# A change to a kernel

A Trainium2 kernel in Tile for eight cores. Each change is traced through the code before it is run; then its result is given, and at the end why.

## The inputs

From the reference program:

~~~python
D_MODEL = 2048
BATCH = 1
SEQ = 512
DEPTH = 1
RW_HEADS = 16
RW_HEAD = 64
RW_DIM = RW_HEADS * RW_HEAD
DECAY_LORA = 96
ICLR_LORA = 96
GATE_LORA = 256
GN_EPS = 64e-5
ATT_HEADS = 16
ATT_KV_HEADS = 4
ATT_GROUP = ATT_HEADS // ATT_KV_HEADS
ATT_HEAD = 64
ATT_Q_DIM = ATT_HEADS * ATT_HEAD
ATT_KV_DIM = ATT_KV_HEADS * ATT_HEAD
WINDOW = 128
BLOCK = 128
D_FF = 5632
CONV_W = 3
RMS_EPS = 1e-6
NEG_BIG = -1e30
RW_SHIFT_COLS = 3 * RW_DIM + DECAY_LORA + ICLR_LORA + GATE_LORA
ATT_COLS = ATT_Q_DIM + 2 * ATT_KV_DIM
GATE_COLS = 2 * D_MODEL
IN_COLS = RW_SHIFT_COLS + ATT_COLS + GATE_COLS
kernel_name = "hybrid_rwkv7_swa_gated_convffn"
_drawn_inputs = setup_float32
def setup_float32(seed: int = 0) -> dict:
    key = jax.random.key(0)
    ks = jax.random.split(key, 26)
    f32 = jnp.float32
    L = DEPTH
    nrm = lambda k, shape, s: jax.random.normal(k, shape, f32) * s
    return {
        "x": nrm(ks[0], (BATCH, SEQ, D_MODEL), 1.0),
        "norm1_g": 1.0 + nrm(ks[1], (L, D_MODEL), 0.02),
        "w_in": nrm(ks[2], (L, D_MODEL, IN_COLS), D_MODEL ** -0.5),
        "rw_mu": jax.random.uniform(ks[3], (L, RW_SHIFT_COLS), f32),
        "rw_w0": jax.random.uniform(ks[4], (L, RW_DIM), f32, -6.0, -1.0),
        "rw_w2": nrm(ks[5], (L, DECAY_LORA, RW_DIM), 0.1 * DECAY_LORA ** -0.5),
        "rw_a0": nrm(ks[6], (L, RW_DIM), 0.5),
        "rw_a2": nrm(ks[7], (L, ICLR_LORA, RW_DIM), ICLR_LORA ** -0.5),
        "rw_g2": nrm(ks[8], (L, GATE_LORA, RW_DIM), GATE_LORA ** -0.5),
        "rw_k_k": 0.85 + nrm(ks[9], (L, RW_DIM), 0.02),
        "rw_k_a": 1.0 + nrm(ks[10], (L, RW_DIM), 0.02),
        "rw_r_k": nrm(ks[11], (L, RW_HEADS, RW_HEAD), 0.1),
        "rw_gn_w": 1.0 + nrm(ks[12], (L, RW_DIM), 0.02),
        "rw_gn_b": nrm(ks[13], (L, RW_DIM), 0.02),
        "q_norm_g": 1.0 + nrm(ks[14], (L, ATT_HEAD), 0.02),
        "k_norm_g": 1.0 + nrm(ks[15], (L, ATT_HEAD), 0.02),
        "attn_sinks": nrm(ks[16], (L, ATT_HEADS), 0.5),
        "w_branch": nrm(ks[17], (L, RW_DIM + ATT_Q_DIM, D_MODEL), RW_DIM ** -0.5),
        "w_out": nrm(ks[18], (L, D_MODEL, D_MODEL), D_MODEL ** -0.5),
        "norm2_g": 1.0 + nrm(ks[19], (L, D_MODEL), 0.02),
        "w_up": nrm(ks[20], (L, D_MODEL, 2 * D_FF), D_MODEL ** -0.5),
        "conv_w": nrm(ks[21], (L, CONV_W, 2 * D_FF), CONV_W ** -0.5),
        "conv_b": nrm(ks[22], (L, 2 * D_FF), 0.02),
        "w_down": nrm(ks[23], (L, D_FF, D_MODEL), D_FF ** -0.5),
    }
def setup_float32(seed=0):
    import zlib
    import numpy as np
    out = dict(_drawn_inputs(seed))
    spreads = {}
    factors = {'norm1_g': 4.031,
     'rw_w2': 64.0,
     'rw_k_k': 200.0,
     'rw_k_a': 8.0,
     'rw_gn_w': 200.0,
     'rw_gn_b': 200.0,
     'q_norm_g': 200.0,
     'k_norm_g': 200.0,
     'attn_sinks': 31.4,
     'norm2_g': 32.272,
     'conv_b': 32.296}
    for name, (base, spread) in spreads.items():
        noise = np.random.default_rng([zlib.crc32(name.encode()), seed]).standard_normal(out[name].shape)
        drawn = base * np.exp(spread * noise) if base else spread * noise
        out[name] = __import__('jax').numpy.asarray(drawn.astype(out[name].dtype))
    for name, factor in factors.items():
        out[name] = (out[name] * factor).astype(out[name].dtype)
    return out
def setup_inputs():
    return {k: jnp.asarray(v).astype(jnp.bfloat16) for k, v in setup_float32(0).items()}
~~~

## The kernel

This version passes the check below. Parts that the changes do not touch are left out, as marked.

~~~python
import math
import numpy as np
import ml_dtypes
import concourse.bass as bass
from concourse import mybir
BF = mybir.dt.bfloat16
F32 = mybir.dt.float32
ALU = mybir.AluOpType
ACT = mybir.ActivationFunctionType
AX = mybir.AxisListType
G8 = [list(range(8))]
CORES = ("core_a", "core_b", "hbm")
NEG = -1e30
T = 512
HT = 256
LN_C = -0.5 * math.exp(-0.5)
def input_shard_spec():
    last2 = (None, CORES)
    last3 = (None, None, CORES)
    mid3 = (None, CORES, None)
    return {
        "w_branch": last3, "w_out": last3, "w_down": last3,
        "rw_w0": last2, "rw_a0": last2, "rw_k_k": last2, "rw_k_a": last2,
        "rw_gn_w": last2, "rw_gn_b": last2, "rw_r_k": mid3,
        "rw_w2": last3, "rw_a2": last3, "rw_g2": last3,
        "attn_sinks": last2, "norm2_g": last2,
    }
def _consts():
    p = np.arange(128)
    same = (p[:, None] // 64) == (p[None, :] // 64)
    eye = np.eye(128)
    strict_t = (same & (p[:, None] < p[None, :])).astype(float)
    incl_t = (same & (p[:, None] <= p[None, :])).astype(float)
    strict = strict_t.T
    blk = same.astype(float)
    cb = np.concatenate(
        [eye, strict_t, incl_t, strict_t, incl_t, strict, blk, blk / 64.0, eye - blk / 64.0, np.ones((128, 128)), blk[:, [0, 64]]],
        axis=1,
    ).astype(ml_dtypes.bfloat16)
    d = (128 + p[:, None] - np.arange(256)[None, :]).astype(np.float32)
    ok = (d >= 0) & (d < 128)
    slopes = np.exp2(-8.0 * np.arange(1, 17, dtype=np.float32) / 16).astype(np.float32)
    al = np.where(ok[None], -slopes[:, None, None] * d[None], np.float32(NEG)).astype(np.float32)
    al = al.reshape(8, 2, 128, 256).transpose(0, 2, 1, 3).reshape(8 * 128, 512).copy()
    return cb, al, eye.astype(np.float32)
def kernel(tc, ins, outs):
    nc = tc.nc
    V, S, P, TE, SY = nc.vector, nc.scalar, nc.gpsimd, nc.tensor, nc.sync
    pid = SY.partition_id()
    kvh = pid // 2
    cb_np, al_np, eye_np = _consts()
    cb_d = nc.inline_tensor(cb_np, name="constbf")
    al_d = nc.inline_tensor(al_np, name="alibi")
    ey_d = nc.inline_tensor(eye_np, name="eyef")
    win = ins["w_in"][0].rearrange("(k p) c -> p k c", p=128)
    wup = ins["w_up"][0].rearrange("(k p) c -> p k c", p=128)
    with (
        tc.sbuf_pool(name="keep", bufs=1) as kp,
        tc.psum_pool(name="mm", bufs=3) as pmm,
        tc.psum_pool(name="rw", bufs=3) as prw,
        tc.psum_pool(name="at", bufs=2) as pat,
        tc.manual_schedule(engines={mybir.EngineType.SP}),
    ):
        bp_cm = tc.sbuf_pool(name="big", bufs=1)
        bp = bp_cm.__enter__()
        def big(shape, dt, name, kb):
            return bp.tile(list(shape), dt, name=name, tag=name, offset=int(kb * 1024))
        def mmt(shape=(128, 512), dt=F32):
            return pmm.tile(list(shape), dt, tag="mm", name="mmps")
        def rwt(shape=(128, 512), dt=F32):
            return prw.tile(list(shape), dt, tag="rw", name="rwps")
        def att_t(shape=(128, 512), dt=F32):
            return pat.tile(list(shape), dt, tag="at", name="atps")
        cb = kp.tile([128, 10 * 128 + 2], BF, name="cb")
        cbs = lambda i, n=1: cb[:, i * 128:(i + n) * 128]
        ident_t = kp.tile([128, 128], BF, name="ident")
        ident = ident_t[:]
        mask4, masklow, blk, blk64, center, ones, hsel = (
            cbs(1, 4), cbs(5), cbs(6), cbs(7), cbs(8), cbs(9), cb[:, 10 * 128:10 * 128 + 2])
        eyef = kp.tile([128, 128], F32, name="eyef")
        vg = kp.tile([16, 128], BF, name="vg")
        va = kp.tile([16, 128], BF, name="va")
        vm = kp.tile([4, 128], BF, name="vm")
        V.memset(vm[:], 0.0)
        xs = big([128, 4, 2048], BF, "xs", 48)
        xr = ins["x"][0].rearrange("(t p) d -> p t d", p=128)
        w_l = big([128, 16, 56], BF, "w_l", 88)
        w_r = big([128, 16, 128], BF, "w_r", 94)
        w_k = big([128, 16, 128], BF, "w_k", 90)
        w_v = big([128, 16, 128], BF, "w_v", 98)
        w_q = big([128, 16, 128], BF, "w_q", 80)
        w_kv = big([128, 16, 128], BF, "w_kv", 84)
        lw2 = kp.tile([56, 2, 128], BF, name="lw2")
        la2 = kp.tile([56, 3, 128], BF, name="la2")
        lg2 = kp.tile([56, 5, 128], BF, name="lg2")
# ... lines 96 to 98 left out
        alb = kp.tile([128, 2, 256], F32, name="alb")
        snk = kp.tile([128, 2], BF, name="snk")
        xo = kp.tile([128, 4, 256], BF, name="xo")
        vb = kp.tile([44, 128], BF, name="vb")
        w_b = big([128, 16, 256], BF, "w_b", 24)
        w_o = big([128, 16, 256], BF, "w_o", 32)
        w_u0 = big([128, 8, 2, 704], BF, "w_u0", 114)
        SY.dma_start(out=ident, in_=cb_d[:, 0:128])
        SY.dma_start(out=vg[:], in_=ins["norm1_g"][0].rearrange("(k p) -> k p", p=128))
        SY.dma_start(out=xs[:, 0, :], in_=xr[:, 0, :])
# ... lines 109 to 115 left out
        SY.dma_start(out=w_r[:], in_=win[:, :, bass.ds(pid * 128, 128)])
        SY.dma_start(out=cb[:, 128:], in_=cb_d[:, 128:])
        SY.dma_start(out=lw2[:, 0, :], in_=w2[0:56, :])
        SY.dma_start(out=lw2[0:40, 1, :], in_=w2[56:96, :])
# ... lines 120 to 161 left out
        vcol = kp.tile([128, 32], F32, name="vcol")
        vgp = att_t((128, 16), BF)
        TE.transpose(vgp[:], vg[:], ident[0:16, 0:16])
        V.tensor_copy(vcol[:, 0:16], vgp[:])
        g1 = lambda k: vcol[:, k:k + 1]
        rmask = kp.tile([128, HT], F32, name="rmask")
        P.memset(rmask[:], 1.0)
        P.memset(rmask[:].rearrange("p (c t) -> p c t", t=64)[:, :, 0:1], 0.0)
        hT = big([128, 16, T], BF, "hT", 64)
        rstd = kp.tile([128, T], F32, name="rstd")
        ssq = kp.tile([128, 4], F32, name="ssq")
        junk = big([128, 2048], BF, "junk", 106)
        mhalf = kp.tile([128, 8], F32, name="mhalf")
        V.memset(mhalf[:], -0.5)
        half = kp.tile([128, 1], F32, name="half")
        V.memset(half[:], 0.5)
        lnc = kp.tile([128, 1], F32, name="lnc")
        V.memset(lnc[:], LN_C)
        def rsq_bcast(src, n, scale, add, name, alloc=rwt):
            s = kp.tile([128, 8], F32, name="rsq", tag="rsq" + name, bufs=1)
            sv = s[:, 0:2 * n]
            V.tensor_scalar(sv, src, scale, add, op0=ALU.mult, op1=ALU.add)
            P.tensor_tensor(sv, sv, mhalf[:, 0:2 * n], op=ALU.pow)
            X = kp.tile([128, (n + 1) // 2, 2, 128], F32, name="rsx", tag="rsx" + name[0], bufs=1)
            w = 128 // min(n, 2)
            for i in range(0, n, 2):
                c = min(n, 2)
                V.tensor_copy(X[:, i // 2].rearrange("p j (d t) -> p j d t", t=w),
                              sv.rearrange("p (j n) -> p j n", n=n)[:, :, i:i + c].unsqueeze(3).to_broadcast([128, 2, c, w]))
            outp = []
            for i in range(0, n, 2):
                ps = alloc((128, 2, 128))
                for j in range(2):
                    TE.transpose(ps[:, j, :], X[:, i // 2, j, :], eyef[:])
                outp.append(ps[:].rearrange("p j t -> p (j t)"))
            return outp
        def xprep(h):
            for k4 in range(4):
                ps = att_t((128, 4, HT), BF)
                for kk in range(4):
                    for j in range(2):
                        TE.transpose(ps[:, kk, j * 128:(j + 1) * 128],
                                     xs[:, 2 * h + j, (4 * k4 + kk) * 128:(4 * k4 + kk + 1) * 128], ident)
                d = hT[:, 4 * k4:4 * k4 + 4, h * HT:(h + 1) * HT]
                if k4 % 2 == 0:
                    V.tensor_tensor(d, ps[:], vcol[:, 4 * k4:4 * k4 + 4].unsqueeze(2).to_broadcast([128, 4, HT]), op=ALU.mult)
                else:
                    for kk in range(4):
                        k = 4 * k4 + kk
# ... lines 211 to 214 left out
            (ps,) = rsq_bcast(ssq[:, 2 * h:2 * h + 2], 1, 1.0 / 2048, 1e-6, "x", att_t)
            S.copy(rstd[:, h * HT:(h + 1) * HT], ps)
        xprep(0)
        mu_r, mu_k, mu_v, _, w0, a0, k_k, k_a, gn_w, gn_b, r_k = [vcol[:, 16 + i:17 + i] for i in range(11)]
        mu_l = vcol[0:56, 19:20]
        n2g = lambda a: vcol[:, 27 + a:28 + a]
        kgain = vcol[:, 30:31]
        vx = kp.tile([128, 12], F32, name="vx")
        om_r, om_k, om_v, om_l = vx[:, 0:1], vx[:, 1:2], vx[:, 2:3], vx[0:56, 3:4]
        w0h, a0h, omka, qgain = vx[:, 4:5], vx[:, 5:6], vx[:, 6:7], vx[:, 7:8]
        vps = att_t((128, 4), BF)
        TE.transpose(vps[:], vm[:], ident[0:4, 0:4])
        V.tensor_copy(vcol[:, 16:20], vps[:])
        V.tensor_scalar(vx[:, 0:4], vcol[:, 16:20], -1.0, 1.0, op0=ALU.mult, op1=ALU.add)
        def vectors():
            vps = att_t((128, 11), BF)
            TE.transpose(vps[:], va[0:11, :], ident[0:11, 0:11])
            V.tensor_copy(vcol[:, 20:31], vps[:])
            V.tensor_scalar(vx[:, 4:6], vcol[:, 20:22], 0.5, None, op0=ALU.mult)
            V.tensor_scalar(vx[:, 6:7], k_a, -1.0, 1.0, op0=ALU.mult, op1=ALU.add)
            V.tensor_scalar(vx[:, 7:8], vcol[:, 29:30], 0.125, None, op0=ALU.mult)
        def zmm(w, h, m=128, off=0):
            ps = mmt((128, HT))
            for k in range(16):
                TE.matmul(ps[0:m, :], w[:, k, off:off + m], hT[:, k, h * HT:(h + 1) * HT], start=k == 0, stop=k == 15)
            return ps
        zlast = kp.tile([128, 5], F32, name="zlast")
        V.memset(zlast[:], 0.0)
        hs = lambda h: slice(h * HT, (h + 1) * HT)
        zshift = {n: [kp.tile([128, HT], F32 if n == "k" else BF, name=f"zs_{n}{h}") for h in range(2)] for n in "rkvl"}
        def zrw(n, w, h, mu, om, m=128):
            ps = zmm(w, h, m)
            z = kp.tile([128, 1 + HT], F32, name="zb", tag="zb", bufs=2)
            i = "rkvl".index(n)
            V.tensor_copy(z[0:m, 0:1], zlast[0:m, i if h else 4:(i if h else 4) + 1])
            V.tensor_tensor(z[0:m, 1:1 + HT], ps[0:m, :], rstd[0:m, hs(h)], op=ALU.mult)
            t = kp.tile([128, HT], F32, name="zt", tag="zt", bufs=2)
            S.activation(t[0:m, :], z[0:m, 1:1 + HT], ACT.Copy, scale=om)
            V.scalar_tensor_tensor(zshift[n][h][0:m, :], z[0:m, 0:HT], mu, t[0:m, :], op0=ALU.mult, op1=ALU.add)
            if not h:
                V.tensor_copy(zlast[0:m, i:i + 1], z[0:m, HT:HT + 1])
            return zshift[n][h]
        def gather(out, src, pat, stream):
            with tc.collective(replica_groups=G8, shared_outs=[out], sems=1, stream=stream) as cc:
                (recv,) = cc.sems
                inc = cc.remote_dma_broadcast_einops(out, src, remote_sem=recv, repeat=pat)
                cc.wait_inc(recv, inc, acquire=[out])
        lall = [big([56, 8, HT], BF, f"lall{h}", 4 * h) for h in range(2)]
        zr, zk, zv = {}, {}, {}
        def zstage(h):
            if h:
                xprep(h)
            zl = zrw("l", w_l, h, mu_l, om_l, 56)
            gather(lall[h][:], zl[0:56, :], "R p f -> S p R f", "l")
            zk[h] = zrw("k", w_k, h, mu_k, om_k)
            zr[h] = zrw("r", w_r, h, mu_r, om_r)
            zv[h] = zrw("v", w_v, h, mu_v, om_v)
# ... lines 272 to 275 left out
        pb = kp.tile([128, 8, 65], F32, name="pb")
        V.memset(pb[:, :, 0:1], 1.0)
        MQ = kp.tile([128, 8, 2, 128], BF, name="MQ")
        P.memset(MQ[:], 0.0)
        Hs = [None] + [kp.tile([128, 128], BF, name=f"H{c}", tag="H", bufs=3) for c in range(1, 9)]
        omine = [kp.tile([128, 2, HT], BF, name=f"omine{h}") for h in range(2)]
        orw = [big([128, 8, HT], BF, f"orw{h}", 4 * h) for h in range(2)]
        oat = [big([128, 8, HT], BF, f"oat{h}", 8 + 4 * h) for h in range(2)]
        def rf(name, dt=F32, shape=(128, HT), bufs=1):
            return rp.tile(list(shape), dt, name=name, tag=name, bufs=bufs)
        def c4(ap):
            return ap.rearrange("p (c t) -> p c t", t=64)
        gcol = kp.tile([128, 1], F32, name="gcol")
        gcp = rwt((128, 1))
        for i in range(5):
            TE.matmul(gcp[:], lg2[:, i, :], ones[0:56, 0:1], start=i == 0, stop=i == 4)
        V.tensor_scalar(gcol[:], gcp[:], 0.5, None, op0=ALU.mult)
        def rwkv(h):
            la = lall[h]
# ... lines 295 to 297 left out
            S.activation(sg[:], la[:, 3:8, :], ACT.Tanh, scale=0.5)
            wa = rwt((128, 2, HT))
            TE.matmul(wa[:, 0, :], lw2[:, 0, :], th[:, 0, :], start=True, stop=False)
            TE.matmul(wa[:, 0, :], lw2[0:40, 1, :], th[0:40, 1, :], start=False, stop=True)
            TE.matmul(wa[:, 1, :], la2[:, 0, :], la[:, 1, :], start=True, stop=False)
            TE.matmul(wa[:, 1, :], la2[:, 1, :], la[:, 2, :], start=False, stop=False)
            TE.matmul(wa[:, 1, :], la2[0:24, 2, :], la[0:24, 3, :], start=False, stop=True)
            tw = rf("kb")
            S.activation(tw[:], wa[:, 0, :], ACT.Tanh, scale=0.5, bias=w0h)
# ... lines 307 to 312 left out
            L = rf("L")
            V.tensor_tensor_scan(L[:], rmask[:], lw[:], 0.0, op0=ALU.mult, op1=ALU.add)
            pbh = pb[:, 4 * h:4 * h + 4, :]
            S.activation(pbh[:, :, 1:65], c4(L[:]), ACT.Exp)
# ... lines 317 to 321 left out
            S.activation(sq[:], k[:], ACT.Square, scale=k_k)
            ss = rwt((128, 2, 2))
            for j in range(2):
                TE.matmul(ss[:, j, :], sq[:, j * 128:(j + 1) * 128], hsel, start=True, stop=True)
            sm4 = rf("sm4", F32, (128, 4))
            V.tensor_scalar(sm4[:], ss[:].rearrange("p j d -> p (j d)"), 1e-24, None, op0=ALU.max)
            (rn,) = rsq_bcast(sm4[:], 2, 1.0, 0.0, "k")
            kkn = rf("kkn")
            V.scalar_tensor_tensor(kkn[:], k[:], k_k, rn, op0=ALU.mult, op1=ALU.mult)
            AR = big([128, 2, HT], BF, f"AR{h}", 46.5)
            V.scalar_tensor_tensor(c4(AR[:, 0, :]), c4(kkn[:]), -1.0, Pp, op0=ALU.mult, op1=ALU.mult)
            V.tensor_tensor(c4(AR[:, 1, :]), c4(r[:]), Pt, op=ALU.mult)
            kb = rf("kb")
            V.tensor_tensor(kb[:], kkn[:], a[:], op=ALU.mult)
            BK = big([128, 2, HT], F32, f"BK{h}", 108)
            V.tensor_tensor(BK[:, 0, :], kb[:], eN[:], op=ALU.mult)
            af = rf("lw")
            V.tensor_scalar(af[:], a[:], k_a, omka, op0=ALU.mult, op1=ALU.add)
            kp_ = rf("L")
            V.tensor_tensor(kp_[:], k[:], af[:], op=ALU.mult)
            V.tensor_tensor(BK[:, 1, :], kp_[:], eN[:], op=ALU.mult)
            BKb = big([128, 2, HT], BF, f"BKb{h}", 140)
            S.copy(BKb[:], BK[:])
            TMc = rf("TMc", BF, (128, 2, HT))
            for i in range(2):
                V.tensor_tensor(c4(TMc[:, i, :]), c4(BK[:, i, :]), Pc.to_broadcast([128, 4, 64]), op=ALU.mult)
            rk = rf("rk", BF)
            V.scalar_tensor_tensor(rk[:], r[:], r_k, kp_[:], op0=ALU.mult, op1=ALU.mult)
            bps = rwt((128, HT))
            TE.matmul(bps[:], blk, rk[:], start=True, stop=True)
            bon = rf("bon")
            V.tensor_tensor(bon[:], bps[:], v[:], op=ALU.mult)
            V.tensor_scalar(bon[:], bon[:], gn_b, None, op0=ALU.add)
            gps = rwt((128, HT))
            for i in range(5):
                m = slice(0, 56)
                TE.matmul(gps[:], lg2[m, i, :], sg[m, i, :], start=i == 0, stop=i == 4)
            gt = rf("gt", BF)
            S.activation(gt[:], gps[:], ACT.Identity, scale=0.5, bias=gcol[:])
            tmp = rwt((128, 2, 4, 128), BF)
            for j in range(2):
                TE.transpose(tmp[:, j, 0, :], AR[:, 0, j * 128:(j + 1) * 128], ident)
                for i in range(3):
                    src = TMc[:, i, :] if i < 2 else v[:]
                    TE.transpose(tmp[:, j, 1 + i, :], src[:, j * 128:(j + 1) * 128], ident)
            TM = big([128, 2, 4, 128], BF, f"TM{h}", 106)
            V.tensor_copy(TM[:], tmp[:])
            AT = big([128, 4, 4, 128], BF, f"AT{h}", 136)
            N = [rf("N", BF, (128, 4, 128), bufs=2)] + [None] * 5
            Nt = [None] * 5
            nps = [rwt((128, 2, 128)) for _ in range(2)]
            for hd in range(2):
                rows = slice(hd * 64, hd * 64 + 64)
                for j in range(2):
                    u = 2 * j + hd
                    ts = slice(j * 128, (j + 1) * 128)
                    ps = rwt((128, 512))
                    ar = AR[rows, :, ts]
                    TE.matmul(ps[:, 0:256], BKb[rows, 0, ts], ar, start=True, stop=True)
                    TE.matmul(ps[:, 256:512], BKb[rows, 1, ts], ar, start=True, stop=True)
                    TE.matmul(nps[hd][:, j, :], AR[rows, 0, ts], BKb[rows, 0, ts], start=True, stop=True)
                    V.tensor_tensor(AT[:, u, :, :].rearrange("p a t -> p (a t)"), ps[:], mask4, op=ALU.mult)
            for hd in range(2):
                V.tensor_tensor(N[0][:, hd::2, :], nps[hd][:], masklow.unsqueeze(1).to_broadcast([128, 2, 128]), op=ALU.mult)
            Nt[0] = AT[:, :, 0, :]
            St = rf("S", BF, (128, 4, 128), bufs=2)
            V.tensor_tensor(St[:], Nt[0], ident.unsqueeze(1).to_broadcast([128, 4, 128]), op=ALU.add)
            for lv in range(1, 6):
                p1 = rwt((128, 4, 128))
                for u in range(4):
                    TE.matmul(p1[:, u, :], Nt[lv - 1][:, u, :], N[lv - 1][:, u, :], start=True, stop=True)
                N[lv] = rf("N", BF, (128, 4, 128), bufs=2)
                S.copy(N[lv][:], p1[:])
                if lv < 5:
                    p2 = rwt((128, 4, 128))
                    for u in range(4):
                        TE.matmul(p2[:, u, :], N[lv - 1][:, u, :], Nt[lv - 1][:, u, :], start=True, stop=True)
                    Nt[lv] = rf("Nt", BF, (128, 4, 128), bufs=2)
                    if lv % 2:
                        V.tensor_copy(Nt[lv][:], p2[:])
                    else:
                        S.copy(Nt[lv][:], p2[:])
                p3 = rwt((128, 4, 128))
                for u in range(4):
                    TE.matmul(p3[:, u, :], N[lv][:, u, :], St[:, u, :], start=True, stop=True)
                S2 = rf("S", BF, (128, 4, 128), bufs=2)
                V.tensor_tensor(S2[:], p3[:], St[:], op=ALU.add)
                St = S2
            akv_ps = rwt((128, 4, 64))
            for u in range(4):
                j, hd = u // 2, u % 2
                TE.matmul(akv_ps[:, u, :], AT[:, u, 2, :], TM[:, j, 3, hd * 64:hd * 64 + 64], start=True, stop=True)
            akv = rf("akv", BF, (128, 4, 64))
            S.copy(akv[:], akv_ps[:])
            wz_ps = rwt((128, 4, 2, 64))
            for u in range(4):
                j, hd = u // 2, u % 2
                TE.matmul(wz_ps[:, u, 0, :], St[:, u, :], TM[:, j, 0, hd * 64:hd * 64 + 64], start=True, stop=True)
                TE.matmul(wz_ps[:, u, 1, :], St[:, u, :], akv[:, u, :], start=True, stop=True)
            WZ = rf("WZ", BF, (128, 4, 2, 64))
            V.tensor_copy(WZ[:], wz_ps[:])
            for c in range(2):
                rows = slice(c * 64, c * 64 + 64)
                mq = rwt((128, 2, 2, 64))
                for u in range(4):
                    j, hd = u // 2, u % 2
                    o = slice(hd * 64, hd * 64 + 64)
                    TE.matmul(mq[o, j, 0, :], WZ[rows, u, 0, :], TM[rows, j, 1, o], start=True, stop=True)
                    TE.matmul(mq[o, j, 1, :], TM[rows, j, 1, o], WZ[rows, u, 1, :], start=True, stop=False)
                    TE.matmul(mq[o, j, 1, :], TM[rows, j, 2, o], TM[rows, j, 3, o], start=False, stop=True)
                for hd in range(2):
                    o = slice(hd * 64, hd * 64 + 64)
                    dst = MQ[o, 4 * h + c:4 * h + 4:2, :, o]
                    if hd:
                        S.copy(dst, mq[o])
                    else:
                        V.tensor_copy(dst, mq[o])
            rps = rwt((128, 2, 128))
            yps = rwt((128, 2, 128))
            for u in range(4):
                j, hd = u // 2, u % 2
                o = slice(hd * 64, hd * 64 + 64)
                TE.matmul(rps[o, j, :], WZ[:, u, 0, :], AT[:, u, 1, :], start=True, stop=True)
            Rp = rf("Rp", BF, (128, 2, 128))
            V.tensor_tensor(Rp[:].rearrange("p j t -> p (j t)"), rps[:].rearrange("p j t -> p (j t)"), AR[:, 1, :], op=ALU.add)
            for u in range(4):
                j, hd = u // 2, u % 2
                o = slice(hd * 64, hd * 64 + 64)
                TE.matmul(yps[o, j, :], WZ[:, u, 1, :], AT[:, u, 1, :], start=j == 0, stop=False, skip_group_check=True)
                TE.matmul(yps[o, j, :], TM[:, j, 3, o], AT[:, u, 3, :], start=False, stop=False, skip_group_check=True)
            for c in range(4):
                g = 4 * h + c
                if g == 0:
                    V.tensor_copy(Hs[1][:], MQ[:, 0, 1, :])
                    continue
                TE.matmul(yps[:, c // 2, (c % 2) * 64:(c % 2) * 64 + 64], Hs[g][:], Rp[:, c // 2, (c % 2) * 64:(c % 2) * 64 + 64],
                          start=False, stop=c == 3, skip_group_check=True)
                if g < 7:
                    hp = rwt((128, 128))
                    TE.matmul(hp[:], MQ[:, g, 0, :], Hs[g][:], start=True, stop=True)
                    hq = rf("hq", F32, (128, 128), bufs=2)
                    V.scalar_tensor_tensor(hq[:], Hs[g][:], pb[:, g, 64:65], MQ[:, g, 1, :], op0=ALU.mult, op1=ALU.add)
                    V.tensor_tensor(Hs[g + 1][:], hp[:], hq[:], op=ALU.add)
            yb = rf("sq", BF)
            S.copy(yb[:], yps[:].rearrange("p j t -> p (j t)"))
            yd = rwt((128, HT))
            TE.matmul(yd[:], center, yb[:], start=True, stop=True)
            ydf = rf("kb")
            V.tensor_copy(ydf[:], yd[:])
            ysq = rf("rk", BF)
            S.activation(ysq[:], yd[:], ACT.Square)
            yv = rwt((128, 2, 2))
            for j in range(2):
                TE.matmul(yv[:, j, :], ysq[:, j * 128:(j + 1) * 128], hsel, start=True, stop=True)
            (yr,) = rsq_bcast(yv[:].rearrange("p j d -> p (j d)"), 2, 1.0 / 64, 64e-5, "ky")
            yn = rf("kkn")
            V.tensor_tensor(yn[:], ydf[:], yr, op=ALU.mult)
            V.scalar_tensor_tensor(yn[:], yn[:], gn_w, bon[:], op0=ALU.mult, op1=ALU.add)
            V.tensor_tensor(omine[h][:, 0, :], yn[:], gt[:], op=ALU.mult)
            gather(orw[h][:], omine[h][:, 0, :], "R p f -> S p R f", f"o{h}")
# ... lines 482 to 489 left out
        vtm = rp.tile([128, 4, 64], BF, name="vtm")
        snkf = rp.tile([128, 2], F32, name="snkf")
        V.tensor_copy(snkf[:], snk[:])
        def att(h):
# ... lines 494 to 506 left out
            for j in range(2):
                for b in range(2):
                    TE.matmul(ms[:, j, b, :], sqk[:, b, j * 128:(j + 1) * 128], hsel, start=True, stop=True)
            rqk = rsq_bcast(ms[:].rearrange("p j b d -> p (j b d)"), 4, 1.0 / 64, 1e-6, "q", att_t)
            qn = rf("qn", BF)
# ... lines 512 to 514 left out
            for j in range(2):
                TE.transpose(vp[:, j, :], vz[64:128, j * 128:(j + 1) * 128], ident[64:128, 64:128])
            S.copy(vtm[:, 2 * h:2 * h + 2, :], vp[:])
            sc = big([128, 4, 256], F32, f"sc{h}", 16)
            mx = rf("mx", F32, (128, 4))
# ... lines 520 to 522 left out
            for u in range(4):
                j, hd = u // 2, u % 2
                n = 2 * h + j
                lo = 0 if n else 128
                rows = slice(hd * 64, hd * 64 + 64)
                ps = att_t((128, 256))
                TE.matmul(ps[:, lo:256], qn[rows, j * 128:(j + 1) * 128], kn[rows, n * 128 - 128 + lo:(n + 1) * 128], start=True, stop=True)
                V.tensor_tensor(sc[:, u, lo:], ps[:, lo:], alb[:, hd, lo:], op=ALU.add)
                V.reduce_max(mx[:, u:u + 1], sc[:, u, lo:], axis=AX.X)
            mxa = rf("mxa", F32, (128, 2, 2))
            V.tensor_tensor(mxa[:], mx[:].rearrange("p (j d) -> p j d", d=2), snkf[:].unsqueeze(1).to_broadcast([128, 2, 2]), op=ALU.max)
            nm = rf("nm", F32, (128, 4))
            V.tensor_scalar(nm[:], mxa[:].rearrange("p j d -> p (j d)"), -1.0, None, op0=ALU.mult)
            es = rf("es", F32, (128, 2, 2))
            V.tensor_tensor(es[:], snkf[:].unsqueeze(1).to_broadcast([128, 2, 2]), mxa[:], op=ALU.subtract)
            S.activation(es[:], es[:], ACT.Exp)
            for u in range(4):
                n = 2 * h + u // 2
                lo = 0 if n else 128
                S.activation(pr[:, u, lo:], sc[:, u, lo:], ACT.Exp, bias=nm[:, u:u + 1], accum_out=den[:, u:u + 1])
            V.tensor_tensor(den[:], den[:], es[:].rearrange("p j d -> p (j d)"), op=ALU.add)
            V.reciprocal(den[:], den[:])
            pT_ps = att_t((128, 4, 2, 128), BF)
            for u in range(4):
                n = 2 * h + u // 2
                lo = 0 if n else 128
                V.tensor_scalar(pr[:, u, lo:], pr[:, u, lo:], den[:, u:u + 1], None, op0=ALU.mult)
                for b in range(2):
                    if n or b:
                        TE.transpose(pT_ps[:, u, b, :], pr[:, u, b * 128:(b + 1) * 128], ident)
            if h:
                S.copy(pT[:], pT_ps[:])
            else:
                S.copy(pT[:, 0:2, 1, :], pT_ps[:, 0:2, 1, :])
                S.copy(pT[:, 2:4], pT_ps[:, 2:4])
            op = att_t((128, 2, 128))
            for u in range(4):
                j, hd = u // 2, u % 2
                n = 2 * h + j
                o = slice(hd * 64, hd * 64 + 64)
                if n:
                    TE.matmul(op[o, j, :], vtm[:, n - 1, :], pT[:, u, 0, :], start=True, stop=False)
                TE.matmul(op[o, j, :], vtm[:, n, :], pT[:, u, 1, :], start=n == 0, stop=True)
            S.copy(omine[h][:, 1, :], op[:].rearrange("p j t -> p (j t)"))
            gather(oat[h][:], omine[h][:, 1, :], "R p f -> S p R f", f"a{h}")
        att(0)
        att(1)
        gts = [big([128, 4, HT], BF, f"gts{h}", 40 + 2 * h) for h in range(2)]
        for h in range(2):
            for m in range(4):
                ps = zmm(w_g, h, 128, m * 128)
                gz = kp.tile([128, HT], F32, name="gz", tag="zt", bufs=2)
                V.tensor_tensor(gz[:], ps[:], rstd[:, hs(h)], op=ALU.mult)
                S.activation(gz[:], gz[:], ACT.Tanh, scale=0.5)
                S.activation(gts[h][:, m, :], gz[:], ACT.Identity, scale=0.5, bias=half[:, 0:1])
        rp_cm.__exit__(None, None, None)
        w_u1 = big([128, 8, 2, 704], BF, "w_u1", 84)
        for q in range(2):
            for g in range(2):
                SY.dma_start(out=w_u1[:, 4 * q:4 * q + 4, g, :],
                             in_=wup[:, 8 + 4 * q:12 + 4 * q, bass.ds(pid * 704 + g * 5632, 704)])
        w_uk = lambda k: (w_u0 if k < 8 else w_u1)[:, k % 8]
        w_mix = big([128, 16, 2, 64], BF, "w_mix", 106)
        fp_cm = tc.sbuf_pool(name="ffn", bufs=1, reuse_waits="tile")
# ... lines 587 to 591 left out
        x1T = [kp.tile([128, 2, HT], BF, name=f"x1T{h}") for h in range(2)]
        rstd2 = [kp.tile([128, HT], F32, name=f"rstd2_{h}") for h in range(2)]
        def branch(h):
            for m in range(2):
                acc = []
                for b, src in ((1, oat[h]), (0, orw[h])):
# ... lines 598 to 600 left out
                    t = kp.tile([128, HT], F32, name="bt", tag="bt", bufs=2)
                    V.tensor_tensor(t[:], gts[h][:, 2 * b + m, :], ps[:], op=ALU.mult)
                    acc.append(t)
                V.tensor_tensor(ymine[h][:, m, :], acc[0][:], acc[1][:], op=ALU.add)
            yall.append(big([128, 8, 2, HT], BF, f"yall{h}", 16))
            gather(yall[h][:], ymine[h][:], "R p a f -> S p R a f", f"o{h}")
        def outp(h):
            sqx = kp.tile([128, 2, HT], BF, name="sqx", tag="sqx", bufs=1)
            for m in range(2):
                ps = mmt((128, HT))
                for k in range(16):
                    TE.matmul(ps[:], w_o[:, k, m * 128:(m + 1) * 128], yall[h][:, k // 2, k % 2, :], start=k == 0, stop=k == 15)
                    if k == 0:
                        for j in range(2):
                            TE.matmul(ps[:, j * 128:(j + 1) * 128], xo[:, 2 * h + j, m * 128:(m + 1) * 128], ident,
                                      start=False, stop=False)
                V.tensor_scalar(hmine[h][:, m, :], ps[:], n2g(m), None, op0=ALU.mult)
                S.activation(sqx[:, m, :], ps[:], ACT.Square)
                S.copy(x1T[h][:, m, :], ps[:])
            hall.append(big([128, 8, 2, HT], BF, f"hall{h}", 48 + 8 * h))
            gather(hall[h][:], hmine[h][:], "R p a f -> S p R a f", f"o{h}")
            sp = att_t((128, 2))
            for j in range(2):
                for m in range(2):
                    TE.matmul(sp[:, j:j + 1], sqx[:, m, j * 128:(j + 1) * 128], ones[:, 0:1], start=m == 0, stop=m == 1)
            sm = kp.tile([128, 2], F32, name="sm", tag="sm", bufs=2)
            V.tensor_copy(sm[:], sp[:])
            sall = kp.tile([128, 8, 2], F32, name="sall", tag="sall", bufs=2)
            gather(sall[:], sm[:], "R p f -> S p R f", f"s{h}")
            ssum = kp.tile([128, 2], F32, name="ssum", tag="ssum", bufs=2)
# ... lines 631 to 641 left out
        vcb = fp.tile([128, 44], F32, name="vcb")
# ... lines 643 to 645 left out
        def cvec(j, m):
            if m == 10:
                c = 40 + j
            else:
                c = j * 10 + m
            return vcb[:, c:c + 1]
        halo = fp.tile([128, 11, 2], BF, name="halo")
        fmine = [fp.tile([128, 6, HT], BF, name=f"fmine{h}") for h in range(2)]
        fall = [big([128, 8, 5, HT], BF, f"fall{h}", 24 if h else 64) for h in range(2)]
        frem = [big([64, 8, HT], BF, f"frem{h}", 44 if h else 110) for h in range(2)]
        def conv(m, h):
# ... lines 657 to 664 left out
            u = fp.tile([128, 2 + HT], BF, name="u", tag="u", bufs=6)
# ... lines 666 to 672 left out
            c = fp.tile([128, HT], BF, name="cv", tag="cv", bufs=4)
            c2 = fp.tile([128, HT], F32, name="cv2", tag="cv2", bufs=4)
# ... lines 675 to 678 left out
        def up(h):
            for i in range(6):
                if i < 5:
                    cv = conv(i, h)
                    cg = conv(5 + i, h)
                    s = fp.tile([128, HT], BF, name="sl", tag="sl", bufs=2)
                    S.activation(s[:], cg[:], ACT.Silu)
                    V.tensor_tensor(fmine[h][:, i, :], s[:], cv[:], op=ALU.mult)
                else:
# ... lines 688 to 691 left out
                    s = fp.tile([128, HT], BF, name="sl", tag="sl", bufs=2)
# ... lines 693 to 704 left out
        def down(h):
            for j in range(2):
# ... lines 707 to 716 left out
                om = fp.tile([128, 256], BF, name="om", tag="om", bufs=4)
# ... lines 718 to 726 left out
~~~

## The check

Each version is built for the chip and then run in the instruction-level simulator with its race detector on. The run must end, and the outputs must be finite and agree with the reference within bounds. A version can fail by a data race, a semaphore race, a deadlock, NaN or inf, wrong values, a read of memory that it has not written, or a refusal by the build. The simulator fills memory that was never written with NaN and refuses most reads of bytes that still belong to an earlier tile. Tile gives a tile its slot at its first write; tiles of one tag take their slots in the order in which the code first writes them, while other ready work may be reordered; a deadlock over slots is found when the kernel is built.

## Change 1, to the kernel above

~~~diff
--- before.py
+++ after.py
@@ -33,8 +33,10 @@
     incl_t = (same & (p[:, None] <= p[None, :])).astype(float)
     strict = strict_t.T
     blk = same.astype(float)
+    t64 = lambda m: m[:, 0:64] + m[:, 64:128]
     cb = np.concatenate(
-        [eye, strict_t, incl_t, strict_t, incl_t, strict, blk, blk / 64.0, eye - blk / 64.0, np.ones((128, 128)), blk[:, [0, 64]]],
+        [eye, t64(strict_t), t64(incl_t), t64(strict_t), t64(incl_t), t64(strict), t64(eye), blk, eye - blk / 64.0,
+         np.ones((128, 128)), blk[:, [0, 64]]],
         axis=1,
     ).astype(ml_dtypes.bfloat16)
     d = (128 + p[:, None] - np.arange(256)[None, :]).astype(np.float32)
@@ -71,12 +73,12 @@
             return prw.tile(list(shape), dt, tag="rw", name="rwps")
         def att_t(shape=(128, 512), dt=F32):
             return pat.tile(list(shape), dt, tag="at", name="atps")
-        cb = kp.tile([128, 10 * 128 + 2], BF, name="cb")
-        cbs = lambda i, n=1: cb[:, i * 128:(i + n) * 128]
+        cb = kp.tile([128, 898], BF, name="cb")
         ident_t = kp.tile([128, 128], BF, name="ident")
         ident = ident_t[:]
-        mask4, masklow, blk, blk64, center, ones, hsel = (
-            cbs(1, 4), cbs(5), cbs(6), cbs(7), cbs(8), cbs(9), cb[:, 10 * 128:10 * 128 + 2])
+        mask4 = cb[:, 128:384].rearrange("p (a t) -> p a t", t=64)
+        masklow, eyec, blk, center, ones, hsel = (
+            cb[:, 384:448], cb[:, 448:512], cb[:, 512:640], cb[:, 640:768], cb[:, 768:896], cb[:, 896:898])
         eyef = kp.tile([128, 128], F32, name="eyef")
         vg = kp.tile([16, 128], BF, name="vg")
         va = kp.tile([16, 128], BF, name="va")
@@ -365,61 +367,58 @@
                     src = TMc[:, i, :] if i < 2 else v[:]
                     TE.transpose(tmp[:, j, 1 + i, :], src[:, j * 128:(j + 1) * 128], ident)
             TM = big([128, 2, 4, 128], BF, f"TM{h}", 106)
-            V.tensor_copy(TM[:], tmp[:])
-            AT = big([128, 4, 4, 128], BF, f"AT{h}", 136)
-            N = [rf("N", BF, (128, 4, 128), bufs=2)] + [None] * 5
+            S.copy(TM[:], tmp[:])
+            units = [(2 * j + hd, j, hd, c) for j in range(2) for hd in range(2) for c in range(2)]
+            sl = lambda i: slice(i * 64, i * 64 + 64)
+            tok = lambda j, c: slice(j * 128 + c * 64, j * 128 + c * 64 + 64)
+            AT = big([128, 4, 4, 64], BF, f"AT{h}", 136)
+            N = [rf("N", BF, (128, 4, 64), bufs=2)] + [None] * 5
             Nt = [None] * 5
-            nps = [rwt((128, 2, 128)) for _ in range(2)]
-            for hd in range(2):
-                rows = slice(hd * 64, hd * 64 + 64)
-                for j in range(2):
-                    u = 2 * j + hd
-                    ts = slice(j * 128, (j + 1) * 128)
-                    ps = rwt((128, 512))
-                    ar = AR[rows, :, ts]
-                    TE.matmul(ps[:, 0:256], BKb[rows, 0, ts], ar, start=True, stop=True)
-                    TE.matmul(ps[:, 256:512], BKb[rows, 1, ts], ar, start=True, stop=True)
-                    TE.matmul(nps[hd][:, j, :], AR[rows, 0, ts], BKb[rows, 0, ts], start=True, stop=True)
-                    V.tensor_tensor(AT[:, u, :, :].rearrange("p a t -> p (a t)"), ps[:], mask4, op=ALU.mult)
-            for hd in range(2):
-                V.tensor_tensor(N[0][:, hd::2, :], nps[hd][:], masklow.unsqueeze(1).to_broadcast([128, 2, 128]), op=ALU.mult)
+            nps = rwt((128, 4, 64))
+            for j in range(2):
+                ps = rwt((128, 2, 4, 64))
+                for u, jj, hd, c in units:
+                    if jj != j:
+                        continue
+                    ts = tok(j, c)
+                    ar = AR[sl(hd), :, ts]
+                    TE.matmul(ps[sl(c), hd, 0:2, :], BKb[sl(hd), 0, ts], ar, start=True, stop=True)
+                    TE.matmul(ps[sl(c), hd, 2:4, :], BKb[sl(hd), 1, ts], ar, start=True, stop=True)
+                    TE.matmul(nps[sl(c), u, :], AR[sl(hd), 0, ts], BKb[sl(hd), 0, ts], start=True, stop=True)
+                V.tensor_tensor(AT[:, 2 * j:2 * j + 2, :, :], ps[:], mask4.unsqueeze(1).to_broadcast([128, 2, 4, 64]), op=ALU.mult)
+            V.tensor_tensor(N[0][:], nps[:], masklow.unsqueeze(1).to_broadcast([128, 4, 64]), op=ALU.mult)
             Nt[0] = AT[:, :, 0, :]
-            St = rf("S", BF, (128, 4, 128), bufs=2)
-            V.tensor_tensor(St[:], Nt[0], ident.unsqueeze(1).to_broadcast([128, 4, 128]), op=ALU.add)
+            St = rf("S", BF, (128, 4, 64), bufs=2)
+            V.tensor_tensor(St[:], Nt[0], eyec.unsqueeze(1).to_broadcast([128, 4, 64]), op=ALU.add)
             for lv in range(1, 6):
-                p1 = rwt((128, 4, 128))
-                for u in range(4):
-                    TE.matmul(p1[:, u, :], Nt[lv - 1][:, u, :], N[lv - 1][:, u, :], start=True, stop=True)
-                N[lv] = rf("N", BF, (128, 4, 128), bufs=2)
+                p1 = rwt((128, 4, 64))
+                for u, j, hd, c in units:
+                    TE.matmul(p1[sl(c), u, :], Nt[lv - 1][sl(c), u, :], N[lv - 1][sl(c), u, :], start=True, stop=True)
+                N[lv] = rf("N", BF, (128, 4, 64), bufs=2)
                 S.copy(N[lv][:], p1[:])
                 if lv < 5:
-                    p2 = rwt((128, 4, 128))
-                    for u in range(4):
-                        TE.matmul(p2[:, u, :], N[lv - 1][:, u, :], Nt[lv - 1][:, u, :], start=True, stop=True)
-                    Nt[lv] = rf("Nt", BF, (128, 4, 128), bufs=2)
-                    if lv % 2:
-                        V.tensor_copy(Nt[lv][:], p2[:])
-                    else:
-                        S.copy(Nt[lv][:], p2[:])
-                p3 = rwt((128, 4, 128))
-                for u in range(4):
-                    TE.matmul(p3[:, u, :], N[lv][:, u, :], St[:, u, :], start=True, stop=True)
-                S2 = rf("S", BF, (128, 4, 128), bufs=2)
+                    p2 = rwt((128, 4, 64))
+                    for u, j, hd, c in units:
+                        TE.matmul(p2[sl(c), u, :], N[lv - 1][sl(c), u, :], Nt[lv - 1][sl(c), u, :], start=True, stop=True)
+                    Nt[lv] = rf("Nt", BF, (128, 4, 64), bufs=2)
+                    V.tensor_copy(Nt[lv][:], p2[:])
+                p3 = rwt((128, 4, 64))
+                for u, j, hd, c in units:
+                    TE.matmul(p3[sl(c), u, :], N[lv][sl(c), u, :], St[sl(c), u, :], start=True, stop=True)
+                S2 = rf("S", BF, (128, 4, 64), bufs=2)
                 V.tensor_tensor(S2[:], p3[:], St[:], op=ALU.add)
                 St = S2
             akv_ps = rwt((128, 4, 64))
-            for u in range(4):
-                j, hd = u // 2, u % 2
-                TE.matmul(akv_ps[:, u, :], AT[:, u, 2, :], TM[:, j, 3, hd * 64:hd * 64 + 64], start=True, stop=True)
+            for u, j, hd, c in units:
+                TE.matmul(akv_ps[sl(c), u, :], AT[sl(c), u, 2, :], TM[sl(c), j, 3, sl(hd)], start=True, stop=True)
             akv = rf("akv", BF, (128, 4, 64))
             S.copy(akv[:], akv_ps[:])
             wz_ps = rwt((128, 4, 2, 64))
-            for u in range(4):
-                j, hd = u // 2, u % 2
-                TE.matmul(wz_ps[:, u, 0, :], St[:, u, :], TM[:, j, 0, hd * 64:hd * 64 + 64], start=True, stop=True)
-                TE.matmul(wz_ps[:, u, 1, :], St[:, u, :], akv[:, u, :], start=True, stop=True)
+            for u, j, hd, c in units:
+                TE.matmul(wz_ps[sl(c), u, 0, :], St[sl(c), u, :], TM[sl(c), j, 0, sl(hd)], start=True, stop=True)
+                TE.matmul(wz_ps[sl(c), u, 1, :], St[sl(c), u, :], akv[sl(c), u, :], start=True, stop=True)
             WZ = rf("WZ", BF, (128, 4, 2, 64))
-            V.tensor_copy(WZ[:], wz_ps[:])
+            S.copy(WZ[:], wz_ps[:])
             for c in range(2):
                 rows = slice(c * 64, c * 64 + 64)
                 mq = rwt((128, 2, 2, 64))
@@ -438,17 +437,13 @@
                         V.tensor_copy(dst, mq[o])
             rps = rwt((128, 2, 128))
             yps = rwt((128, 2, 128))
-            for u in range(4):
-                j, hd = u // 2, u % 2
-                o = slice(hd * 64, hd * 64 + 64)
-                TE.matmul(rps[o, j, :], WZ[:, u, 0, :], AT[:, u, 1, :], start=True, stop=True)
+            for u, j, hd, c in units:
+                TE.matmul(rps[sl(hd), j, sl(c)], WZ[sl(c), u, 0, :], AT[sl(c), u, 1, :], start=True, stop=True)
             Rp = rf("Rp", BF, (128, 2, 128))
             V.tensor_tensor(Rp[:].rearrange("p j t -> p (j t)"), rps[:].rearrange("p j t -> p (j t)"), AR[:, 1, :], op=ALU.add)
-            for u in range(4):
-                j, hd = u // 2, u % 2
-                o = slice(hd * 64, hd * 64 + 64)
-                TE.matmul(yps[o, j, :], WZ[:, u, 1, :], AT[:, u, 1, :], start=j == 0, stop=False, skip_group_check=True)
-                TE.matmul(yps[o, j, :], TM[:, j, 3, o], AT[:, u, 3, :], start=False, stop=False, skip_group_check=True)
+            for u, j, hd, c in units:
+                TE.matmul(yps[sl(hd), j, sl(c)], WZ[sl(c), u, 1, :], AT[sl(c), u, 1, :], start=j + c == 0, stop=False, skip_group_check=True)
+                TE.matmul(yps[sl(hd), j, sl(c)], TM[sl(c), j, 3, sl(hd)], AT[sl(c), u, 3, :], start=False, stop=False, skip_group_check=True)
             for c in range(4):
                 g = 4 * h + c
                 if g == 0:
~~~

### Trace

1. The diff, hunk by hunk.
 - `_consts`: adds `t64` (folds 128 columns to 64); `cb` becomes eye, five folded masks, folded eye, blk, center, ones, hsel; `blk / 64.0` goes.
 - `cb` tile: 898 columns. `mask4` becomes a 3D view, `eyec` is new, `blk64` and `cbs` go.
 - `rwkv`: the `TM` copy moves to ScalarE; `AT`, `N`, `Nt`, `St` shrink to 64 columns; `nps` becomes one tile of tag `rw` instead of two; `ps` becomes one per `j` instead of one per `u`.
 - The level loop `p1`, `p2`, `p3`, then `akv_ps` and `wz_ps`, get 64-row contractions `sl(c)`; the `Nt` copies go to VectorE and the `WZ` copy to ScalarE.
 - `rps` and `yps` get 64-row contractions `sl(c)` with outputs at `sl(hd)` and columns `sl(c)`.

2. Constant layout. Widths: 128, then 6 × 64 = 384 up to 512, blk to 640, center to 768, ones to 896, hsel to 898. The slices `128:384`, `384:448`, `448:512`, `512:640`, `640:768`, `768:896`, `896:898` agree. The DMA `out=cb[:, 128:], in_=cb_d[:, 128:]` moves 770 columns on both sides, and `ident` takes the first 128. Folding a block-diagonal mask puts each block's own columns in 0:64, since the other half is zero. Partition 70 of `t64(strict_t)` has ones for columns above 6, as needed. Does any reader of `blk64` remain? None is printed; parts of `att` and others are left out, so an unseen reader cannot be excluded.

3. Shapes. `ar = AR[sl(hd), :, ts]` is 64 × 2 × 64; `ps[sl(c), hd, 0:2, :]` is 64 × 2 × 64. `ps` has 2 × 4 × 64 = 512 fp32, exactly one bank. The product with `mask4.unsqueeze(1).to_broadcast([128, 2, 4, 64])` matches `AT[:, 2 * j:2 * j + 2, :, :]`, with one PSUM input. `eyec` replaces `ident` in `St`, matching the compact form. All close on the shapes.

4. Algebra of the level loop. For u = 0, c = 1: `p1[64:128, 0, :]` contracts `Nt[64:128, 0, :]` with `N[64:128, 0, :]`, the lower diagonal block of the old product. `p2`, `p3`, `akv_ps` and `wz_ps` do likewise. `WZ` keeps its meaning (token on the partition), so the unchanged `mq` loop still reads correct operands. `rps[sl(hd), j, sl(c)]` sums over the 64 tokens of chunk c, which the mask made the only nonzero ones before.

5. Are the accumulation bits of `yps` right? Unit (0,0,0,0) has `start=j + c == 0` true and clears the bank on quadrants 0 and 1; the `TM` matmul adds to the same columns. Unit c = 1 has start false on fresh columns and overwrites, then adds. hd = 1, c = 0 clears quadrants 2 and 3 only. For j = 1 no clear occurs, and columns 128:256 are still clear. The later `Hs` matmuls add over both halves. The flags close.

6. Slots of `rw`, three. `nps`, then `ps` for j = 0 and j = 1: three live at most, and each `ps` is released by its `AT` product. Later `rps` goes before `yps`, with `hp` as a third. No cycle over slots appears. The `TM` copy on ScalarE precedes the reads of `TM` through tracked dependencies.

7. Which rows of the array write each PSUM bank? In the old code the contraction rows `hd * 64` went to `nps[hd]`, one tile per hd, and to one `ps` per u. `mq` is likewise one tile per c, with row tile `rows` fixed. So each tile had one row tile.

8. Now `nps = rwt((128, 4, 64))` and `ps` take both. The units for j = 0 come as (u,hd,c) = (0,0,0), (0,0,1), (1,1,0), (1,1,1). The `nps` writes are:
 - hd 0, c 0: rows 0–63, output partitions 0–63, columns 0:64.
 - hd 0, c 1: rows 0–63, output partitions 64–127.
 - hd 1, c 0: rows 64–127, output partitions 0–63, columns 64:128.
 The first and third use different row tiles and write quadrants 0 and 1 of the same bank. The same holds for `ps[sl(c), hd, ...]`, in a bank of its own.

9. Is anything ordering them? They write disjoint columns, so no data dependency makes one wait for another, and both sit on the TensorE queue. The Trainium skill's PSUM page says that different row tiles cannot access one PSUM bank at the same time, that software must synchronise them, and that two such writes into one bank × quadrant raised a collision at 4 or more fp32 columns; here each write has 64 or 128. The TensorE page describes matmuls on different row groups as running concurrently, starting about 4 ns apart. Its in-order start and completion does not separate overlapping streams. Tile gives two TensorE instructions queue order only, which does not suffice across row tiles. No VectorE or ScalarE step falls between them: the `AT` product comes after all four units, and the `N[0]` product after both `j`.

10. Could an intervening matmul on the other column tile separate them? Between `nps` hd 0, c 1 and `nps` hd 1, c 0 stand only the two `ps` matmuls of hd 1, c 0, which use rows 64–127 and need not wait for rows 0–63. For `ps` itself, hd 1, c 0 follows hd 0, c 1 with one `nps` matmul of hd 0 between; the streams on rows 64–127 can begin while rows 0–63 are busy. With c 1 still writing partitions 64–127 and hd 1, c 1 following, the pairs recur. Nothing closes the suspicion.

11. Remaining places. `p1`, `p2`, `p3`, `akv_ps`, `wz_ps`: row tile c writes partitions `sl(c)`, so different row tiles hit different quadrants; the measured rule by bank × quadrant lets these through, though the row-tile statement is by bank. `rps[sl(hd), j, sl(c)]` is worse: units c = 0 and c = 1 of one (j, hd) are adjacent, with rows 0–63 and 64–127 into the same bank and the same quadrants. `yps` has the same pattern with `WZ[sl(c)]` and `TM[sl(c)]`. These are further instances of the same conflict.

12. Weighing. Layout, masks, accumulation flags and slots hold. The first fault met is in the `nps` and `ps` matmuls of `rwkv(0)`, where two row tiles write one bank and quadrant with nothing between; `rps` and `yps` repeat it. The forecast is a PSUM bank conflict, reported as a data race. The remaining doubt is whether the two streams are judged to overlap.

Verdict before the run: it fails with a data race (chance of passing: 14 in 100).

### Result

The version failed with a data race.

~~~text
concourse.bass_interp.WorkerRaceCondition: Worker process crashed during simulation: 1 (exit code 1), 2 (exit code 1), 3 (exit code 1), 4 (exit code 1), 5 (exit code 1), 6 (exit code 1), 7 (exit code 1), 8 (exit code 1)
Worker 1 raised bass_rust.PsumBankConflict: PSUM bank conflict (core 0): PE WRITE(rwps_491) and the earlier PE WRITE(rwps_491) both use PSUM bank 4, partitions 0-31, and nothing orders them: the earlier instruction is PE instruction #398 and engine PE is only synchronized with PE instructions through #378. PSUM collision: two Tensor Engine matmuls from different row tiles (stationary operands at SBUF partitions 0 and 64, tiling mode 64x64) write the same PSUM bank quadrant (partitions 0-63 and 0-63) without ordering. The PE array runs different row tiles of one tiling mode concurrently; on trn [cut]
Prior Instruction I-493 :  PE Matmult out=[dt.float32@rwps_491_set+128:[[512, 64], [1, 128]]] in=[dt.bfloat16@AR0_445_set:[[512, 64], [256, 2], [1, 64]], dt.bfloat16@BKb0_457_set+256:[[512, 64], [1, 64]]] start_tensor_calc=True stop_tensor_calc=True tile_size=(64, 64) tile_position=(0, 0) ldweights=False  layer=timed_kernel
Current Instruction I-498 :  PE Matmult out=[dt.float32@rwps_491_set+256:[[512, 64], [1, 128]]] in=[dt.bfloat16@AR0_445_set+32768:[[512, 64], [256, 2], [1, 64]], dt.bfloat16@BKb0_457_set+32768:[[512, 64], [1, 64]]] start_tensor_calc=True stop_tensor_calc=True tile_size=(64, 64) tile_position=(64, 0) ldweights=False  layer=timed_kernel
Prior Instruction Traceback:
File "kernel.py", line 477, in kernel
rwkv(0)
File "kernel.py", line 386, in rwkv
TE.matmul(ps[sl(c), hd, 2:4, :], BKb[sl(hd), 1, ts], ar, start=True, stop=True)
~~~

## Trying a fix

Steps 8 and 9 found this fault. I-493 is the `2:4` matmul of hd 0, c 0, stationary partition 0; I-498 is the `0:2` matmul of hd 1, c 0, partition 64. Both write `rwps_491`, bank 4; PE is synchronized only through #378, short of #398. Step 11's `rps` and `yps` need splitting too.

~~~diff
--- before.py
+++ after.py
@@ -375,17 +375,17 @@
             N = [rf("N", BF, (128, 4, 64), bufs=2)] + [None] * 5
             Nt = [None] * 5
-            nps = rwt((128, 4, 64))
-            for j in range(2):
+            for hh in range(2):
                 ps = rwt((128, 2, 4, 64))
-                for u, jj, hd, c in units:
-                    if jj != j:
+                nps = rwt((128, 2, 64))
+                for u, j, hd, c in units:
+                    if hd != hh:
                         continue
                     ts = tok(j, c)
                     ar = AR[sl(hd), :, ts]
-                    TE.matmul(ps[sl(c), hd, 0:2, :], BKb[sl(hd), 0, ts], ar, start=True, stop=True)
-                    TE.matmul(ps[sl(c), hd, 2:4, :], BKb[sl(hd), 1, ts], ar, start=True, stop=True)
-                    TE.matmul(nps[sl(c), u, :], AR[sl(hd), 0, ts], BKb[sl(hd), 0, ts], start=True, stop=True)
-                V.tensor_tensor(AT[:, 2 * j:2 * j + 2, :, :], ps[:], mask4.unsqueeze(1).to_broadcast([128, 2, 4, 64]), op=ALU.mult)
-            V.tensor_tensor(N[0][:], nps[:], masklow.unsqueeze(1).to_broadcast([128, 4, 64]), op=ALU.mult)
+                    TE.matmul(ps[sl(c), j, 0:2, :], BKb[sl(hd), 0, ts], ar, start=True, stop=True)
+                    TE.matmul(ps[sl(c), j, 2:4, :], BKb[sl(hd), 1, ts], ar, start=True, stop=True)
+                    TE.matmul(nps[sl(c), j, :], AR[sl(hd), 0, ts], BKb[sl(hd), 0, ts], start=True, stop=True)
+                V.tensor_tensor(AT[:, hh::2, :, :], ps[:], mask4.unsqueeze(1).to_broadcast([128, 2, 4, 64]), op=ALU.mult)
+                V.tensor_tensor(N[0][:, hh::2, :], nps[:], masklow.unsqueeze(1).to_broadcast([128, 2, 64]), op=ALU.mult)
             Nt[0] = AT[:, :, 0, :]
             St = rf("S", BF, (128, 4, 64), bufs=2)
@@ -436,13 +436,16 @@
                     else:
                         V.tensor_copy(dst, mq[o])
-            rps = rwt((128, 2, 128))
-            yps = rwt((128, 2, 128))
-            for u, j, hd, c in units:
-                TE.matmul(rps[sl(hd), j, sl(c)], WZ[sl(c), u, 0, :], AT[sl(c), u, 1, :], start=True, stop=True)
             Rp = rf("Rp", BF, (128, 2, 128))
-            V.tensor_tensor(Rp[:].rearrange("p j t -> p (j t)"), rps[:].rearrange("p j t -> p (j t)"), AR[:, 1, :], op=ALU.add)
-            for u, j, hd, c in units:
-                TE.matmul(yps[sl(hd), j, sl(c)], WZ[sl(c), u, 1, :], AT[sl(c), u, 1, :], start=j + c == 0, stop=False, skip_group_check=True)
-                TE.matmul(yps[sl(hd), j, sl(c)], TM[sl(c), j, 3, sl(hd)], AT[sl(c), u, 3, :], start=False, stop=False, skip_group_check=True)
+            yps = [rwt((128, 2, 64)) for _ in range(2)]
+            for c in range(2):
+                for u in range(4):
+                    j, hd = u // 2, u % 2
+                    TE.matmul(yps[c][sl(hd), j, :], WZ[sl(c), u, 1, :], AT[sl(c), u, 1, :], start=j == 0, stop=False, skip_group_check=True)
+                    TE.matmul(yps[c][sl(hd), j, :], TM[sl(c), j, 3, sl(hd)], AT[sl(c), u, 3, :], start=False, stop=False, skip_group_check=True)
+                rps = rwt((128, 2, 64))
+                for u in range(4):
+                    j, hd = u // 2, u % 2
+                    TE.matmul(rps[sl(hd), j, :], WZ[sl(c), u, 0, :], AT[sl(c), u, 1, :], start=True, stop=True)
+                V.tensor_tensor(Rp[:, :, sl(c)], rps[:], AR[:, 1, :].rearrange("p (j t) -> p j t", t=128)[:, :, sl(c)], op=ALU.add)
             for c in range(4):
                 g = 4 * h + c
@@ -450,6 +453,6 @@
                     V.tensor_copy(Hs[1][:], MQ[:, 0, 1, :])
                     continue
-                TE.matmul(yps[:, c // 2, (c % 2) * 64:(c % 2) * 64 + 64], Hs[g][:], Rp[:, c // 2, (c % 2) * 64:(c % 2) * 64 + 64],
-                          start=False, stop=c == 3, skip_group_check=True)
+                TE.matmul(yps[c % 2][:, c // 2, :], Hs[g][:], Rp[:, c // 2, (c % 2) * 64:(c % 2) * 64 + 64],
+                          start=False, stop=c >= 2, skip_group_check=True)
                 if g < 7:
                     hp = rwt((128, 128))
@@ -459,5 +462,6 @@
                     V.tensor_tensor(Hs[g + 1][:], hp[:], hq[:], op=ALU.add)
             yb = rf("sq", BF)
-            S.copy(yb[:], yps[:].rearrange("p j t -> p (j t)"))
+            for c in range(2):
+                S.copy(yb[:].rearrange("p (j t) -> p j t", t=128)[:, :, sl(c)], yps[c][:])
             yd = rwt((128, HT))
             TE.matmul(yd[:], center, yb[:], start=True, stop=True)
~~~

Each 64-row matmul group now keeps one row tile per PSUM tile: `ps` and `nps` by hd, `rps` and `yps` by c. At most three `rw` slots are live: two `yps` with one `rps` or `hp`. Both `yps` tiles clear their bits at j 0 and overwrite at j 1. The main doubt is the full-row `Hs` matmul into a bank that the row tile at 64 wrote, though it waits for `Rp`, computed after those writes. The step-2 slices add a small risk. Chance of passing: 87 in 100.

The patched version passed the check.

The pass shows that the split satisfies the checker, in a simulator run and not on a chip. One row tile per PSUM tile holds for `ps`, `nps`, `rps` and for the 64-row matmuls of `yps`, not for every 64-row group: `p1`, `p2`, `p3`, `akv_ps` and `wz_ps` still take both row tiles, each in its own quadrants. The patch cures the fault and keeps the 64-row contractions. It gives up the merged `N[0]`, `Rp` and `yb` operations, each now done in two halves. No run tested the `rps` and `yps` split alone. The check asks for no other change. Step 11 notes that the general row-tile statement is by bank, and no run on a chip tests the tiles that still take both.

## Why change 1 failed

The rule stands in the message and in the Trainium skill's PSUM page: different row tiles of one tiling mode may not write one bank quadrant unordered, even in disjoint columns. Before the change, `nps` was one tile per `hd`, `ps` one per `u`, and `rps` and `yps` took full 128-row contractions. A chip would be harmed: the skill reports measured error 1004 for such writes at 4 or more fp32 columns, and the reported ones have 128.

The trace in hindsight. The forecast was right, by the right cause. Steps 8 and 9 decided it, and both hold. The result settles step 12's doubt: the checker does treat the two streams as concurrent. The first pair reported is in `ps`. That `nps`, `rps` and `yps` would be reported too is not run; the patched version splits all of them. Step 11's `p1` pattern stays in the patched version, so the checker accepts different row tiles in different quadrants of one bank. The pass also bears out the layout, masks and algebra of steps 2 to 4.

To carry over. When a full-array matmul is cut into 64-row contractions, list for each PSUM tile which operand start partitions write each bank quadrant; two different ones in one tiling mode with no ordering between them collide, even in disjoint columns.
